# A change to a kernel

A Trainium2 kernel in Tile. Each change is traced through the code before it is run; then its result is given, and at the end why.

## The inputs

From the reference program:

~~~python
D_MODEL = 1024
BATCH = 1
SEQ = 512
DEPTH = 1
DEC_BATCH = 8
DEC_SEQ = 4
PAST_LEN = 4096
PAGE_SIZE = 128
BR_WIDTH = D_MODEL
N_BRANCH = 4
SSD_HEAD_DIM = 64
SSD_HEADS = BR_WIDTH // SSD_HEAD_DIM
SSD_GROUPS = 2
SSD_STATE = 128
SSD_CONV = 4
SSD_CONV_DIM = BR_WIDTH + 2 * SSD_GROUPS * SSD_STATE
S5_GROUP = 16
S5_GROUPS = BR_WIDTH // S5_GROUP
S5_STATE = 64
ML_HEADS = 4
ML_HEAD_DIM = BR_WIDTH // ML_HEADS
MEM_TOKENS = 256
XA_HEADS = 4
XA_HEAD_DIM = BR_WIDTH // XA_HEADS
CHUNK = 64
EPS = 1e-6
IN_SIZES = (BR_WIDTH, SSD_CONV_DIM, SSD_HEADS, BR_WIDTH, BR_WIDTH, BR_WIDTH, BR_WIDTH, BR_WIDTH,
            ML_HEADS, ML_HEADS, BR_WIDTH, BR_WIDTH, BR_WIDTH, BR_WIDTH, N_BRANCH * D_MODEL)
D_IN = sum(IN_SIZES)
kernel_name = 'hybrid_ssd_s5_mlstm_memxattn_step'
_first_inputs = setup_inputs
_narrow_inputs = setup_inputs
~~~

The reference program's inputs, by name, type and shape:

~~~text
x_prompt: float32 [1, 512, 1024]
x_sample: float32 [8, 4, 1024]
mem_prompt: float32 [1, 256, 1024]
cache_mem_k: float32 [1, 8, 256, 4, 256]
cache_mem_v: float32 [1, 8, 256, 4, 256]
state_ssd_conv: float32 [1, 8, 3, 1536]
state_ssd: float32 [1, 8, 16, 64, 128]
state_s5_re: float32 [1, 8, 64, 64]
state_s5_im: float32 [1, 8, 64, 64]
state_mlstm_c: float32 [1, 8, 4, 256, 256]
state_mlstm_n: float32 [1, 8, 4, 256]
state_mlstm_m: float32 [1, 8, 4]
norm_in: float32 [1, 1024]
w_in: float32 [1, 1024, 15896]
b_gate: float32 [1, 4096]
b_igate: float32 [1, 4]
b_fgate: float32 [1, 4]
ssd_conv_w: float32 [1, 4, 1536]
ssd_conv_b: float32 [1, 1536]
ssd_dt_bias: float32 [1, 16]
ssd_a_log: float32 [1, 16]
ssd_d: float32 [1, 16]
ssd_norm: float32 [1, 1024]
s5_a_re: float32 [1, 64, 64]
s5_a_im: float32 [1, 64, 64]
s5_log_dt: float32 [1, 64]
s5_b_re: float32 [1, 64, 64, 16]
s5_b_im: float32 [1, 64, 64, 16]
s5_c_re: float32 [1, 64, 16, 64]
s5_c_im: float32 [1, 64, 16, 64]
s5_d: float32 [1, 1024]
s5_glu_w: float32 [1, 1024, 1024]
s5_glu_b: float32 [1, 1024]
ml_norm: float32 [1, 4, 256]
mem_norm: float32 [1, 1024]
w_mem_kv: float32 [1, 1024, 2048]
w_down: float32 [1, 4, 1024, 1024]
w_out: float32 [1, 1024, 1024]
final_norm: float32 [1024]
~~~

## The kernel

This version passes the check below. Parts that the changes do not touch are left out, as marked.

~~~python
from contextlib import ExitStack
import concourse.bass as bass
import concourse.tile as tile
from concourse import mybir
from concourse.masks import make_identity
from concourse._compat import with_exitstack
F32 = mybir.dt.float32
F32R = mybir.dt.float32r
AF = mybir.ActivationFunctionType
ALU = mybir.AluOpType
AX = mybir.AxisListType
PSUM = bass.MemoryType.PSUM
MUL, ADD, SUB, MAX, MIN = ALU.mult, ALU.add, ALU.subtract, ALU.max, ALU.min
P = 128
D = 1024
TP = 512
NB = 8
TS = 32
NT = TP + TS
HALF = NT // 2
NK = D // P
EPS = 1e-6
NEG = -1.0e30
GSQ = (0.7978845608028654 * 0.044715) ** 0.5
C_Z_SSD, C_XBC, C_DT, C_U, C_Z_S5 = 0, 1024, 2560, 2576, 3600
C_Q, C_K, C_V, C_I, C_F, C_O, C_Z_ML = 4624, 5648, 6672, 7696, 7700, 7704, 8728
C_QX, C_ZX, C_G = 9752, 10776, 11800
@with_exitstack
def hybrid_kernel(ctx: ExitStack, tc: tile.TileContext, I, O):
    nc = tc.nc
    V, G, S, T = nc.vector, nc.gpsimd, nc.scalar, nc.tensor
    dma = nc.sync.dma_start
    cst = ctx.enter_context(tc.tile_pool(name="cst", bufs=1))
    wp = ctx.enter_context(tc.tile_pool(name="wp", bufs=2))
    psg = ctx.enter_context(tc.tile_pool(name="psg", bufs=2, space=PSUM))
    pst = ctx.enter_context(tc.tile_pool(name="pst", bufs=4, space=PSUM))
    def ctile(shape, name, dt=F32):
        return cst.tile(shape, dt, name=name, tag=name)
    def bank(name="bk"):
        return pst.tile([P, 512], F32, name=name, tag="bk")
    def bc(ap, axis, n):
        ap = ap.unsqueeze(axis)
        shape = list(ap.shape)
        shape[axis] = n
        return ap.to_broadcast(shape)
    def copy(eng, out, in_):
        if eng is S:
            S.copy(out, in_)
        else:
            eng.tensor_copy(out, in_)
    def tt(eng, out, a, b, op):
        eng.tensor_tensor(out, a, b, op)
    def stt(out, a, s, b, op0, op1):
        V.scalar_tensor_tensor(out, a, s, b, op0, op1)
    def cmul(e1, e2, outr, outi, ar, ai, br, bi, t1, t2):
        tt(e1, outr, ar, br, MUL)
        tt(e2, t1, ai, bi, MUL)
        tt(e1, outr, outr, t1, SUB)
        tt(e2, outi, ar, bi, MUL)
        tt(e1, t2, ai, br, MUL)
        tt(e2, outi, outi, t2, ADD)
    st0 = ctx.enter_context(ExitStack())
    x0 = st0.enter_context(tc.tile_pool(name="x0", bufs=2, side="right", reuse_waits="tile"))
    def load(w):
        raw = wp.tile([P, NK, P], F32, name="raw", tag="raw", bufs=3)
        dma(raw, w.rearrange("(k p) c -> p k c", p=P))
        return raw
    def wcols(c0):
        return I["w_in"][0][:, c0:c0 + P]
    xn, qraw = [], []
    QL = (2, 3, 4)
    nrow = x0.tile([P, D], F32, name="nrow", tag="nrow", bufs=1)
    for c in range(5):
        xt = x0.tile([P if c < 4 else TS, D], F32, name="xt", tag=f"xt{c}", bufs=1)
# ... lines 75 to 90 left out
    def exp_pow(out, x):
        p = x.shape[0]
        e = ecol[0:p, :]
        while len(e.shape) < len(x.shape):
            e = e.unsqueeze(1)
        tt(G, out, e.to_broadcast(list(x.shape)), x, ALU.pow)
    def rsqrt_col(out, ss, scale):
        p, n = ss.shape
        G.tensor_scalar(out, ss, scale, EPS, MUL, ADD)
        tt(G, out, out, nhalf[0:p, :].to_broadcast([p, n]), ALU.pow)
    mneg = ctile([P, P], "mneg")
    G.memset(mneg, 0.0)
    G.affine_select(out=mneg, in_=mneg, pattern=[[1, P]], compare_op=ALU.is_ge, fill=NEG, base=0, channel_multiplier=-1)
    mnegs = ctile([TS, NB, 4], "mnegs")
    G.affine_select(out=mnegs, in_=mneg[0:TS, 0:TS].rearrange("p (b t) -> p b t", t=4), pattern=[[-4, NB], [0, 4]],
                    compare_op=ALU.is_ge, fill=NEG, base=0, channel_multiplier=1)
# ... lines 107 to 109 left out
    G.affine_select(out=bmask, in_=bmask, pattern=[[-4, NB], [1, TS]], compare_op=ALU.is_ge, fill=0.0, base=0,
                    channel_multiplier=0)
    G.affine_select(out=bmask, in_=bmask, pattern=[[4, NB], [-1, TS]], compare_op=ALU.is_ge, fill=0.0, base=3,
                    channel_multiplier=0)
    brow = ctile([96, NB], "brow")
    G.memset(brow, 1.0)
    G.affine_select(out=brow[0:TS], in_=brow[0:TS], pattern=[[-4, NB]], compare_op=ALU.is_ge, fill=0.0, base=0,
                    channel_multiplier=1)
    G.affine_select(out=brow[0:TS], in_=brow[0:TS], pattern=[[4, NB]], compare_op=ALU.is_ge, fill=0.0, base=3,
                    channel_multiplier=-1)
# ... lines 120 to 122 left out
    e2f = x0.tile([112, 16], F32, name="e2f", tag="e2f", bufs=1)
# ... lines 124 to 128 left out
    oh = ctile([P, NK, NT], "oh", F32R)
    ol = ctile([P, NK, NT], "ol", F32R)
    kst = [cst.tile([P, 2, NT], F32R, name=f"kst{q}", tag=f"st{q}") for q in range(4)]
    merged = ctile([P, NK, NT], "merged")
    x2, o2 = (xh, xl), (oh, ol)
    ev = ctx.enter_context(tc.tile_pool(name="ev", bufs=2))
    def halves(t):
        return t.rearrange("p (a t) -> p a t", a=2)
    def unit(w, op, perm=False, raw=None, cols=HALF, nh=2, apart=False, later=False, cuts=None):
        if raw is None:
            raw = load(w)
        hi = wp.tile([P, NK, P], F32R, name="whi", tag="whi")
        lo = wp.tile([P, NK, P], F32R, name="wlo", tag="wlo")
        rv, hv, lv = raw, hi, lo
        if perm:
            rv = raw.rearrange("p k (g c) -> p k g c", c=16)
            hv = hi.rearrange("p k (c g) -> p k g c", g=8)
            lv = lo.rearrange("p k (c g) -> p k g c", g=8)
        S.copy(hv, rv)
        tt(V, lv, rv, hv.bitcast(F32), SUB)
        ps = psg.tile([P, 2, 512], F32, name="pu", tag="pu")
        xhi, xlo = op
        def part(rng):
            for k in range(NK):
                for wt, xt, first in ((hi, xhi, k == 0), (hi, xlo, False), (lo, xhi, False)):
                    last = k == NK - 1 and wt is lo
                    for a in rng:
                        c0, c1 = cuts[a] if cuts else (a * cols, (a + 1) * cols)
                        T.matmul(ps[:, a, 0:c1 - c0], wt[:, k, :], xt[:, k, c0:c1], start=first, stop=last)
        if later:
            return ps, part
        for rng in ([(a,) for a in range(nh)] if apart else (range(nh),)):
            part(rng)
        return ps
    def zgate(pool, c0, tag="zz", bufs=None):
        pu = unit(wcols(c0), x2)
        z = pool.tile([P, NT], F32, name="zz", tag=tag, bufs=bufs)
        S.activation(halves(z), pu[:, :, 0:HALF], AF.Tanh, scale=0.5)
        stt(halves(z), halves(z), 1.0, pu[:, :, 0:HALF], ADD, MUL)
        return z
    def put(hv, lv, v, scale):
        S.activation(hv, v, AF.Copy, scale=scale)
        stt(lv, v, scale, hv.bitcast(F32), MUL, SUB)
    def take(src, scale):
        for i in range(NK):
            put(oh[:, i, :], ol[:, i, :], src[i], scale)
    def gate_down(k, first=False):
        gq = []
        for i in range(NK + 2):
            if i < NK:
                pg = unit(wcols(C_G + k * D + i * P), x2)
                g = ev.tile([P, NT], F32, name="gt", tag="gt")
                S.activation(halves(g), pg[:, :, 0:HALF], AF.Tanh, scale=0.5, bias=colh("b_gate", k * NK + i))
                gq.append(g)
                yield
            if i < 1:
                continue
            if i > NK:
                return
            g = gq[i - 1]
            pd = unit(I["w_down"][0, k][:, (i - 1) * P:i * P], o2)
            if first:
                stt(halves(merged[:, i - 1, :]), halves(g), 1.0, pd[:, :, 0:HALF], ADD, MUL)
            else:
                stt(halves(g), halves(g), 1.0, pd[:, :, 0:HALF], ADD, MUL)
                tt(G, merged[:, i - 1, :], merged[:, i - 1, :], g, ADD)
            yield i
    def step(gen, n=1):
        for _ in range(n):
            next(gen, None)
    early = []
    EC, NE, ECUT = 1, 2, ((0, 256), (256, NT))
    for c in range(5):
        n = P if c < 4 else TS
        sq = x0.tile([P, D], F32, name="sq", tag="sq")
        ss = x0.tile([P, 1], F32, name="ss", tag="ss")
        S.activation(sq[0:n], xn[c], AF.Square, accum_out=ss[0:n])
        r = x0.tile([P, 1], F32, name="r", tag="r")
# ... lines 207 to 230 left out
    xp0 = xp0c.enter_context(tc.tile_pool(name="xp0", bufs=1, side="left", reuse_waits="tile"))
    rowA = xp0.tile([116, P], F32, name="rowA", tag="rowA")
# ... lines 233 to 250 left out
    rowB = xp0.tile([40, P], F32, name="rowB", tag="rowB")
# ... lines 252 to 260 left out
    def col(nm, i):
        o = offs[nm] + i
        return colA[:, o:o + 1]
    def colh(nm, i):
        o = offs[nm] + i
        return colH[:, o:o + 1]
    xp0c.close()
    xac = ExitStack()
    xa = xac.enter_context(tc.tile_pool(name="xa", bufs=1, side="right", reuse_waits="tile"))
    krow = [kst[i // 2][:, i % 2, 0:512].rearrange("p (r m) -> p r m", r=2) for i in range(NK)]
    vh, vl = (xa.tile([P, 2, D], F32R, name=n, tag=n) for n in ("vh", "vl"))
    qs = xa.tile([P, 8, TS], F32, name="qxs", tag="qxs")
    zs = xa.tile([P, 8, TS], F32, name="zxs", tag="zxs")
# ... lines 274 to 287 left out
    xm = xmc.enter_context(tc.tile_pool(name="xm", bufs=1, side="right", reuse_waits="tile"))
    mh = xm.tile([P, NK, 256], F32R, name="mh", tag="mh")
    mlo = xm.tile([P, NK, 256], F32R, name="mlo", tag="mlo")
    xm0c = ExitStack()
    xm0 = xm0c.enter_context(tc.tile_pool(name="xm0", bufs=1, side="right", reuse_waits="tile"))
    for c in range(2):
        xt = xm0.tile([P, D], F32, name="mt", tag="mt", bufs=2)
        dma(xt, I["mem_prompt"][0, c * P:(c + 1) * P, :])
        sc = xm0.tile([P, 2], F32, name="msc", tag="msc")
        sq = xm0.tile([P, D], F32, name="msq", tag="msq")
        S.activation(sq, xt, AF.Square, accum_out=sc[:, 0:1])
# ... lines 299 to 301 left out
        for hb in range(2):
# ... lines 303 to 307 left out
            f = xm0.tile([P, 4, P], F32, name="mf", tag="mf")
# ... lines 309 to 313 left out
        pu = unit(wcols(C_QX + i * P), x2)
# ... lines 315 to 317 left out
    def mem_units():
        for i in range(16):
            pu = unit(I["w_mem_kv"][0][:, i * P:(i + 1) * P], (mh, mlo), cols=256, nh=1)
            src = xm.tile([P, 256], F32, name="vfm", tag="vfm", bufs=2)
# ... lines 322 to 329 left out
            mo = xm.tile([P, 2, P], F32, name="mo", tag="mo", bufs=2)
# ... lines 331 to 338 left out
    mflat = merged.rearrange("p k t -> p (k t)")
    moff = [0]
    def mtemp(n):
        moff[0] += n
        assert moff[0] <= NK * NT
        return mflat[:, moff[0] - n:moff[0]]
# ... lines 345 to 364 left out
    xk = xmc.enter_context(tc.tile_pool(name="xk", bufs=2, side="right", reuse_waits="tile"))
    pacc = pst.tile([P, 512], F32, name="pacc3", tag="bk")
    for b in range(NB):
        step(mu, 2)
        qm = xk.tile([P, 8, TS], F32, name="qmx", tag="qmx")
        tt(G, qm, qs, bc(bmask[:, b, :], 1, 8), MUL)
        kb = xk.tile([P, 2, D], F32, name="kb", tag="kb")
# ... lines 372 to 374 left out
        for h in range(4):
            kt_ = xk.tile([P, 2, 256], F32, name="kbt", tag="kbt")
# ... lines 377 to 386 left out
    xv = xac.enter_context(tc.tile_pool(name="xv", bufs=2, side="right", reuse_waits="tile"))
    xp = xac.enter_context(tc.tile_pool(name="xh", bufs=1, side="right", reuse_waits="tile"))
    sc = xv.tile([P, 2], F32, name="xss", tag="xss")
    V.tensor_reduce(sc[:, 0:1], pacc[:, 0:256], AX.X, MAX)
    V.tensor_scalar(sc[:, 0:1], sc[:, 0:1], -1.0 / 16.0, None, MUL)
    ps_ = xv.tile([P, 256], F32, name="pss", tag="pss", bufs=1)
# ... lines 393 to 398 left out
    pts = xv.tile([P, 2, P], F32, name="pts", tag="pts", bufs=1)
    V.tensor_copy(pts.rearrange("p m t -> p (m t)"), pb[:, 0:256])
    def heads_():
        for h in range(4):
            qrow = slice(2 * h, 2 * h + 2)
            qx = (oh[:, qrow], ol[:, qrow])
            pr_ = xp.tile([P, 4, 256], F32, name="prb", tag="prb", bufs=2)
            sc = xp.tile([P, 8], F32, name="xsc", tag="xsc", bufs=2)
# ... lines 407 to 423 left out
            ph, pl = (xp.tile([P, 2, TP], F32R, name=n, tag=n) for n in ("ph", "pl"))
# ... lines 425 to 430 left out
            for dt in range(2):
                pb = bank("ppv")
                es = slice(h * 256 + dt * P, h * 256 + (dt + 1) * P)
                for m in range(2):
                    for j, (v_, p_) in enumerate(((vh, ph), (vh, pl), (vl, ph))):
                        T.matmul(pb, v_[:, m, es], p_[:, m, :], start=m == 0 and j == 0, stop=m == 1 and j == 2)
                zz = zgate(xp, C_ZX + h * 256 + dt * P)
                yield
                V.tensor_copy(zs[:, 2 * h + dt, :], zz[:, TP:NT])
                y = zz[:, 0:TP]
                tt(V, y, y, pb, MUL)
                put(oh[:, 2 * h + dt, 0:TP], ol[:, 2 * h + dt, 0:TP], y, 0.5)
    s5c = ExitStack()
    s5 = s5c.enter_context(tc.tile_pool(name="s5", bufs=1, side="left", reuse_waits="tile"))
    NV = 80
    def pt_(shape, name, dt=F32):
        return s5.tile(shape, dt, name=name, tag=name)
# ... lines 448 to 462 left out
    def s5_setup():
# ... lines 464 to 474 left out
        are, aim, adr, adi = (ac[:, i, :] for i in range(4))
# ... lines 476 to 478 left out
        MAGIC = 12582912.0
# ... lines 480 to 560 left out
        yield
        pd = bank("pd")
        T.transpose(pd[0:16, 0:64], sdg, ident[0:64, 0:64])
        V.tensor_copy(d16, pd[0:16, 0:64])
    hd = heads_()
    pacc = pst.tile([P, 512], F32, name="pacc4", tag="bk")
    def s5_rot(q):
        er, ei = ev_[q][:, 0], ev_[q][:, 1]
        G.memset(er[:, :, :, 0:1], 1.0)
        G.memset(ei[:, :, :, 0:1], 0.0)
        for m in range(6):
            n = 1 << m
            t1, t2 = (mflat[:, (2 * q + i) * 256:(2 * q + i) * 256 + 8 * n].rearrange("p (f a k) -> p f a k", f=2, a=4) for i in range(2))
            wm = tuple(bc(pw8[:, ri, m, 8 * q:8 * q + 8].rearrange("p (f a) -> p f a", a=4), 3, n) for ri in range(2))
            cmul(G, G, er[:, :, :, n:2 * n], ei[:, :, :, n:2 * n], er[:, :, :, 0:n], ei[:, :, :, 0:n], *wm, t1, t2)
    su = s5_setup()
    for b in range(NB):
        step(hd)
        step(su, 2)
        pm = xv.tile([P, 8, TS], F32, name="pmx", tag="qmx")
        tt(G, pm, pts.rearrange("p m (h t) -> p (m h) t", h=4), bc(bmask[:, b, :], 1, 8), MUL)
        for m in range(2):
            vb = xv.tile([P, D], F32, name="vb", tag="vb")
            dma(vb, I["cache_mem_v"][0, b, m * P:(m + 1) * P].rearrange("p h d -> p (h d)"))
            for h in range(4):
                T.matmul(pacc[32 * h:32 * h + 32, 0:256], pm[:, 4 * m + h, :], vb[:, h * 256:(h + 1) * 256],
                         start=b == 0 and m == 0, stop=b == 7 and m == 1, tile_position=(0, 32 * h))
    step(hd, 16)
    step(su, 4)
    stp = [cst.tile([P, 2, NT], F32, name=f"st{q}", tag=f"st{q}") for q in range(4)]
    stag = [stp[i // 2][:, i % 2] for i in range(NK)]
    ev_ = [t[:, :, 0:512].rearrange("p f (r a k) -> p r f a k", r=2, a=4) for t in stp]
    for q in range(4):
        s5_rot(q)
    os2 = xv.tile([P, 256], F32, name="os2", tag="pss", bufs=1)
    V.tensor_copy(os2, pacc[:, 0:256])
# ... lines 597 to 599 left out
    yv = xv.tile([P, 8, TS], F32, name="yvx", tag="yvx", bufs=1)
    for dt in range(2):
        tt(V, yv.rearrange("p (h a) t -> p a h t", a=2)[:, dt], pb[:, dt * P:(dt + 1) * P].rearrange("p (h t) -> p h t", h=4),
           zs.rearrange("p (h a) t -> p a h t", a=2)[:, dt], MUL)
    put(oh[:, :, TP:NT], ol[:, :, TP:NT], yv, 0.5)
    xac.close()
    gd = gate_down(3, first=True)
    s5d = s5c.enter_context(tc.tile_pool(name="s5d", bufs=2, space=bass.MemoryType.DRAM))
    s5r = s5c.enter_context(tc.tile_pool(name="s5r", bufs=1, side="right", reuse_waits="tile"))
    kds = [s5d.tile([16, 8, 240], F32, name=f"kd{i}", tag=f"kd{i}", bufs=1) for i in range(2)]
    kz = s5r.tile([16, 8, P], F32, name="kz", tag="kt")
# ... lines 611 to 613 left out
    def s5_in(f):
        pu = unit(wcols(C_U + f * P), x2, perm=True)
        uf = s5r.tile([P, 8, NV], F32, name="uf", tag="uf", bufs=1)
        G.memset(uf[:, 4:8, 0:8], 0.0)
        G.memset(uf[:, 0:4, 72:80], 0.0)
        S.copy(uf[:, :, 8:42], pu[:, 0, 0:272].rearrange("p (k s) -> p s k", s=8))
        S.copy(uf[:, :, 42:72], pu[:, 1, 0:240].rearrange("p (k s) -> p s k", s=8))
        us = pu[:, 1, 240:272].rearrange("p (b t) -> p t b", t=4)
        V.tensor_copy(uf[:, 0:4, 0:8], us)
        V.tensor_copy(uf[:, 4:8, 72:80], us)
        U = s5r.tile([P, 8, NV], F32, name="U", tag="U", bufs=2)
        ud = s5d.tile([8, P, NV], F32, name="ud", tag="ud")
        dma(ud.rearrange("q p k -> p q k")[:, ::-1], uf)
        dma(U, ud.rearrange("q (c g) k -> (q c) g k", g=8))
        return U
    def s5_mats(f):
        gs = slice(4 * f, 4 * f + 4)
        def e4(a, m):
            return bc(a[:, 0:m, gs].rearrange("p l a -> p a l"), 3, 16)
        bm = s5r.tile([P, 2, 4, 8, 16], F32, name="bm", tag="bm")
        q1 = s5r.tile([P, 4, 9, 16], F32, name="q1", tag="sc1")
        q2 = s5r.tile([P, 4, 9, 16], F32, name="q2", tag="sc2")
        bbrf, bbif = bc(bbr[:, gs, :], 2, 8), bc(bbi[:, gs, :], 2, 8)
        cmul(V, G, bm[:, 0], bm[:, 1], e4(pwr, 8), e4(pwi, 8), bbrf, bbif, q1[:, :, 0:8, :], q2[:, :, 0:8, :])
        bt = s5r.tile([P, 2, 4, P], F32, name="bt", tag="bt")
        for ri in range(2):
            pb = bank("pbt")
            for a in range(4):
                T.transpose(pb[:, a * P:(a + 1) * P], bm[:, ri, a].rearrange("p l c -> p (l c)"), ident)
            copy(S if ri else V, bt[:, ri].rearrange("p a n -> p (a n)"), pb)
        cm = s5r.tile([P, 8, 9, 16], F32, name="cm", tag="cm", bufs=2)
        cmv = cm.rearrange("p (a b) l c -> p a b l c", b=2)
        ctrf, ctif = bc(ctr[:, gs, :], 2, 9), bc(cti[:, gs, :], 2, 9)
        q1 = s5r.tile([P, 4, 9, 16], F32, name="q1", tag="sc1")
        q2 = s5r.tile([P, 4, 9, 16], F32, name="q2", tag="sc2")
        tt(G, q1, e4(pwr, 9), ctrf, MUL)
        tt(V, q2, e4(pwi, 9), ctif, MUL)
        for g2 in range(2):
            pr = slice(64 * g2, 64 * g2 + 64)
            tt(V, cmv[0:64, :, g2], q1[pr], q2[pr], SUB)
        q1 = s5r.tile([P, 4, 9, 16], F32, name="q1", tag="sc1")
        q2 = s5r.tile([P, 4, 9, 16], F32, name="q2", tag="sc2")
        tt(G, q1, e4(pwi, 9), ctrf, MUL)
        tt(G, q2, e4(pwr, 9), ctif, MUL)
        for g2 in range(2):
            pr = slice(64 * g2, 64 * g2 + 64)
            stt(cmv[64:128, :, g2], q1[pr], -1.0, q2[pr], MUL, SUB)
        bbs = s5r.tile([P, 4, 2, 16], F32, name="bbs", tag="bbs")
        for ri, src in enumerate((bbr, bbi)):
            for g2 in range(2):
                V.tensor_copy(bbs[64 * ri:64 * ri + 64, :, g2, :], src[64 * g2:64 * g2 + 64, gs])
        pk = bank("pk")
        for g2 in range(2):
            for a in range(4):
                T.matmul(pk[32 * a:32 * a + 16, g2 * P:(g2 + 1) * P], bbs[:, a, g2, :],
                         cm[:, 2 * a + g2, 0:8, :].rearrange("p l c -> p (l c)"), start=True, stop=True,
                         tile_position=(0, 32 * a))
        kt = s5r.tile([16, 8, P], F32, name="kt", tag="kt")
        for a in range(4):
            copy(S if a % 2 else V, kt[:, 2 * a:2 * a + 2, :].rearrange("p g x -> p (g x)"), pk[32 * a:32 * a + 16, 0:256])
        dk = s5r.tile([16, 8, 16], F32, name="dk", tag="bbs")
        tt(G, dk, bc(ident[0:16, 0:16], 1, 8), bc(d16[:, 8 * f:8 * f + 8], 2, 16), MUL)
        tt(G, kt[:, :, 0:16], kt[:, :, 0:16], dk, ADD)
        kd = kds[f % 2]
        dma(kd[:, :, 112:240], kt)
        tp = s5r.tile([P, 8, P], F32, name="tp", tag="tp", bufs=2)
        dma(tp, bass.AP(tensor=kd.tensor, offset=kd.offset, ap=[[16, 8], [8 * 240, 16], [240, 8], [1, P]]))
        return bt, cm, tp, ev_[f // 2][:, :, f % 2]
    def s5_scan(f, U, bt, E):
# ... lines 683 to 691 left out
        gr = s5r.tile([P, 4, 64], F32, name="gr", tag="gr")
        gi = s5r.tile([P, 4, 64], F32, name="gi", tag="gi")
        t1 = s5r.tile([P, 4, 64], F32, name="t1", tag="t1")
        t2 = s5r.tile([P, 4, 64], F32, name="t2", tag="t2")
# ... lines 696 to 705 left out
        hs_ = s5r.tile([P, 8, 73], F32, name="hs", tag="hs")
        hsv = hs_.rearrange("p (a b) k -> p a b k", b=2)
        G.memset(hs_[:, :, 8:9], 0.0)
        t1 = s5r.tile([P, 4, 64], F32, name="t1", tag="t1")
        t2 = s5r.tile([P, 4, 64], F32, name="t2", tag="t2")
        t3 = s5r.tile([P, 4, 64], F32, name="t3", tag="t3")
        t4 = s5r.tile([P, 4, 64], F32, name="t4", tag="t4")
# ... lines 713 to 724 left out
        t1 = s5r.tile([P, NB, 4], F32, name="s1", tag="t1")
        t2 = s5r.tile([P, NB, 4], F32, name="s2", tag="t2")
# ... lines 727 to 731 left out
    def s5_y(f, U, cm, tp, hs_):
        yj = s5r.tile([P, 8, 72], F32, name="yj", tag="uf")
        for hb in range(2):
            py = bank("py")
            for g4 in range(4):
                g = 4 * hb + g4
                o = py[:, g4 * 72:(g4 + 1) * 72]
                T.matmul(o, tp[:, g, :], U[:, g, 0:72], start=True, stop=False)
                T.matmul(o, cm[:, g, 1:9, :].rearrange("p l c -> p (l c)"), hs_[:, g, 0:72], start=False, stop=True)
            S.copy(yj[:, 4 * hb:4 * hb + 4, :].rearrange("p g k -> p (g k)"), py[:, 0:288])
        yt = s5r.tile([P, 8, 72], F32, name="yt", tag="yt")
        yd = s5d.tile([P, 8, 72], F32, name="yd", tag="yd")
        dma(yd, yj)
        dma(yt, yd.rearrange("(j c) g k -> (c g) j k", c=16))
        return yt
    def s5_out(f, yt):
        pn = [bank("pn0"), bank("pn1")]
        T.matmul(pn[0][:, 0:272], permid, yt[:, :, 8:42].rearrange("p j k -> p k j"), start=True, stop=True)
        T.matmul(pn[1][:, 0:240], permid, yt[:, :, 42:72].rearrange("p j k -> p k j"), start=True, stop=True)
        T.matmul(pn[1][:, 240:272], permid, yt[:, 0:4, 0:8].rearrange("p j b -> p b j"), start=True, stop=True)
        for a in range(2):
            y = pn[a][:, 0:HALF]
            ga = stag[f][:, a * HALF:(a + 1) * HALF]
            S.activation(ga, y, AF.Square, scale=GSQ)
            stt(ga, ga, 0.7978845608028654, y, ADD, MUL)
            S.activation(ga, ga, AF.Tanh)
            stt(ga, ga, 1.0, y, ADD, MUL)
    us_, mt_, yt = [s5_in(0)], s5_mats(0), None
    step(gd)
    us_.append(s5_in(1))
    step(gd)
    for f in range(8):
        bt, cm, tp, E = mt_
# ... lines 765 to 769 left out
        yt = s5_y(f, us_[f], cm, tp, hs_)
        if f < 6:
            us_.append(s5_in(f + 2))
        step(gd, (1, 2, 2, 2, 2, 1, 2, 2)[f])
    s5_out(7, yt)
    ph = bank("pho")
    T.transpose(ph[0:64, 0:P], hp, ident)
    ho = [s5r.tile([P, 4, P], F32, name="ho", tag=t) for t in ("sc1", "sc2")]
# ... lines 778 to 785 left out
    s5c.close()
    step(gd, 16)
    mid = ctx.enter_context(tc.tile_pool(name="mid", bufs=1, side="right", reuse_waits="tile"))
    def mtile(shape, name, dt=F32):
        return mid.tile(shape, dt, name=name, tag=name)
    AM = mtile([48, NT], "AM", F32R)
# ... lines 792 to 795 left out
    def glu(gl):
# ... lines 797 to 800 left out
        for i in range(NK):
            pg = unit(I["s5_glu_w"][0][:, i * P:(i + 1) * P], o2)
            sg = gl.tile([P, NT], F32, name="sg", tag="sg")
# ... lines 804 to 810 left out
    with tc.tile_pool(name="sd", bufs=1, side="right", reuse_waits="tile") as sd:
        def dtile(shape, name, dt=F32):
            return sd.tile(shape, dt, name=name, tag=name)
        def head_pair(pool, j):
            hp2 = pool.tile([112, 2, 64], F32R, name="hp2", tag="hp2")
            V.tensor_copy(hp2, bc(e2[:, 2 * j:2 * j + 2], 2, 64))
            return hp2.rearrange("p h q -> p (h q)")
        glp = tc.tile_pool(name="glp", bufs=1, side="left", reuse_waits="tile")
# ... lines 819 to 821 left out
        raw = wp.tile([P, NK, P], F32, name="raw", tag="raw", bufs=3)
# ... lines 823 to 825 left out
        pu = unit(None, x2, raw=raw)
# ... lines 827 to 835 left out
        BC = dtile([P, 4, NT], "BC")
# ... lines 837 to 841 left out
        AH = dtile([112, NT], "AH", F32R)
        dec = dtile([P, 128], "dec")
        sdpc = ExitStack()
        sdp = sdpc.enter_context(tc.tile_pool(name="sdp", bufs=1, side="right", reuse_waits="tile"))
        TM = sdp.tile([P, 4, P], F32, name="TM", tag="TM")
        btok = sdp.tile([P, 4, 2, P], F32, name="btok", tag="btok")
        cbT = sdp.tile([P, 2, TP], F32, name="cbT", tag="cbT")
        decP = dec[:, 0:64].rearrange("p (c h) -> p c h", c=4)
        decS = dec[:, 64:128].rearrange("p (j b) -> p j b", j=8)
        def rows():
            with tc.tile_pool(name="sx", bufs=1, side="left", reuse_waits="tile") as sx:
                smask = sx.tile([16, NT], F32, name="smask", tag="smask")
# ... lines 854 to 856 left out
                X = sx.tile([96, NT], F32, name="spX", tag="spX")
                e = sx.tile([96, NT], F32, name="spe", tag="spe")
                z = sx.tile([96, NT], F32, name="spz", tag="spz")
                q = sx.tile([96, NT], F32, name="spq", tag="spq")
                sp = sx.tile([96, NT], F32, name="sp", tag="sp")
                V.tensor_scalar(halves(X), pu[0:96, :, 0:HALF], bcol[:, 0:1], bcol[:, 1:2], ADD, MUL)
                irow = sx.tile([4, NT], F32, name="irow", tag="irow")
# ... lines 864 to 880 left out
                lfrow = sx.tile([4, NT], F32, name="lfrow", tag="lfrow")
                V.tensor_scalar(lfrow, sp[64:68, :], -1.0, None, MUL)
                RS = sx.tile([P, NT], F32, name="RS", tag="RS")
# ... lines 884 to 888 left out
                la = sx.tile([16, NT], F32, name="la", tag="spX")
                V.tensor_scalar(la, sp[0:16], nega, -1.0, MUL, MUL)
                acs = sx.tile([16, NT], F32, name="acs", tag="acs")
# ... lines 892 to 895 left out
                tl = sx.tile([16, NT], F32, name="tl", tag="spe")
# ... lines 897 to 903 left out
                eacs = sx.tile([16, NT], F32, name="eacs", tag="spz")
                S.activation(eacs, acs, AF.Exp)
                for o, src in ((0, acs), (64, eacs)):
                    S.copy(AH[o:o + 16], src)
                    hs = sx.tile([16, NT], F32, name="hs", tag="spq")
# ... lines 909 to 911 left out
                dd = sx.tile([16, 4, 16], F32, name="dd", tag="dd")
# ... lines 913 to 928 left out
                d0 = sx.tile([4, NT], F32, name="d0", tag="spX")
                d1 = sx.tile([4, NT], F32, name="d1", tag="spe")
                V.tensor_copy(d0, lfrow)
                V.tensor_copy(d1, irow)
                m0 = sx.tile([4, 12], F32, name="m0", tag="m0")
                mt = sx.tile([4, NB], F32, name="mt", tag="mt")
# ... lines 935 to 939 left out
                mrow = sx.tile([4, NT], F32, name="mrow", tag="spz")
                V.tensor_tensor_scan(mrow, d0, d1, 0.0, ADD, MAX)
                yield
                brw = sx.tile([4, NT], F32, name="brw", tag="spq")
# ... lines 944 to 947 left out
                MR = sx.tile([P, NT], F32, name="MR", tag="RS")
                G.memset(MR, 0.0)
                yield
                bs = sx.tile([4, NT], F32, name="bs", tag="sp")
                tt(V, bs, irow, brw, SUB)
                V.tensor_copy(MR[0:4], bs)
                am = sx.tile([4, NT], F32, name="am", tag="spX")
# ... lines 955 to 957 left out
                wi_ = sx.tile([4, NT], F32, name="wi_", tag="irow")
                we = sx.tile([4, NT], F32, name="we", tag="lfrow")
# ... lines 960 to 973 left out
                dm = sx.tile([4, 12, 4], F32, name="dm", tag="dd")
# ... lines 975 to 996 left out
        srp = tc.tile_pool(name="sdr", bufs=2, side="right", reuse_waits="tile")
        sr = srp.__enter__()
        for q in range(3):
            cvr = sr.tile([24, 512], F32, name="cvr", tag="M", bufs=1)
# ... lines 1001 to 1005 left out
        CW = 572
        def conv(ct):
            pu = unit(wcols(C_XBC + ct * P), x2)
            R = sr.tile([P, CW], F32, name="cR", tag="cR")
# ... lines 1010 to 1016 left out
            y = sr.tile([P, CW], F32, name="cY", tag="cY", bufs=1)
# ... lines 1018 to 1024 left out
        def samp(t):
            return t[:, 515:571].rearrange("p (b s) -> p b s", s=7)[:, :, 0:4]
# ... lines 1027 to 1044 left out
        gd = gate_down(1)
        for j in range(8):
            g = j // 4
            R, y = conv(j)
            x = sr.tile([P, TP], F32, name="xj", tag="xj", bufs=1)
# ... lines 1050 to 1056 left out
            xd = sr.tile([P, 4, 2, 64], F32, name="xd", tag="xd", bufs=1)
            xe = sr.tile([P, 4, 2, 64], F32, name="xe", tag="xe", bufs=1)
# ... lines 1059 to 1061 left out
            M = sr.tile([P, 2, TP], F32, name="M", tag="M", bufs=1)
# ... lines 1063 to 1076 left out
            Y = sr.tile([P, TP], F32, name="Y", tag="Y", bufs=1)
# ... lines 1078 to 1081 left out
            SS = sr.tile([P, 4, P], F32, name="SS", tag="SS", bufs=1)
# ... lines 1083 to 1089 left out
            fo = sr.tile([P, P], F32, name="fo", tag="fo")
# ... lines 1091 to 1098 left out
            ea = sr.tile([P, 3 * P], F32, name="ea", tag="ea", bufs=1)
# ... lines 1100 to 1109 left out
        for q in range(3):
# ... lines 1111 to 1113 left out
            cvo = sr.tile([27, 512], F32, name="cvo", tag="M", bufs=1)
# ... lines 1115 to 1119 left out
        srp = tc.tile_pool(name="sds", bufs=2, side="right", reuse_waits="tile")
        sr = srp.__enter__()
        mqp = tc.tile_pool(name="mlq", bufs=1, side="left", reuse_waits="tile")
        mq = mqp.__enter__()
        qs, ks, vs = (mq.tile([P, 8, TS], F32, name=n, tag=n) for n in ("qs", "ks", "vs"))
        def ml_qkv(h, dst):
            for t, keep, c0, sc in zip(dst, (qs, ks, vs), (C_Q, C_K, C_V), (1.0, 1.0 / 16.0, 1.0)):
                for dt in range(2):
                    pu = unit(wcols(c0 + h * 256 + dt * P), x2)
                    S.mul(halves(t[:, dt]), pu[:, :, 0:HALF], sc)
                    if dt == 0:
                        yield
                V.tensor_copy(keep[:, 2 * h:2 * h + 2, :], t[:, :, TP:NT])
                yield
        bstk = sr.tile([96, 2, P], F32R, name="bstk", tag="bstk", bufs=1)
        cbs = sr.tile([TS, 2, TS], F32, name="cbs", tag="cbs", bufs=1)
        for g in range(2):
# ... lines 1137 to 1139 left out
            bf = sr.tile([TS, P], F32, name="bf", tag="bf", bufs=1)
# ... lines 1141 to 1145 left out
        Ms = sr.tile([TS, 16, TS], F32, name="Ms", tag="Ms", bufs=1)
# ... lines 1147 to 1154 left out
        xds = sr.tile([TS, 16, 64], F32, name="xds", tag="xds", bufs=1)
        xeh = sr.tile([96, 8, P], F32R, name="xeh", tag="xeh", bufs=1)
        for hb in range(2):
# ... lines 1158 to 1162 left out
            xef = sr.tile([TS, 8, 64], F32, name="xef", tag="rsc", bufs=1)
# ... lines 1164 to 1169 left out
        pacc = pst.tile([P, 512], F32, name="pacc", tag="bk")
        qkv = [mq.tile([P, 2, NT], F32, name=n, tag=n) for n in ("qh", "kh", "vh")]
        qg = ml_qkv(0, qkv)
        for b in range(NB):
# ... lines 1174 to 1176 left out
            bm = sr.tile([96, 2, P], F32R, name="bmk", tag="bmk")
            V.tensor_scalar(bm, bstk.bitcast(F32), brow[:, b:b + 1], None, MUL)
            cmk = sr.tile([P, 2, TS], F32, name="cmk", tag="cmk")
            tt(V, cmk, BC[:, 2:4, TP:NT], bc(bmask[:, b, :], 1, 2), MUL)
            for hb in range(2):
                so = sr.tile([P, 4, P], F32, name="so", tag="so", bufs=4)
                dma(so, I["state_ssd"][0, b, 8 * hb:8 * hb + 8].rearrange("(j h) q n -> (h q) j n", h=2))
                sT = sr.tile([P, 4, P], F32, name="sT", tag="sT")
# ... lines 1185 to 1200 left out
        py = bank("pys")
        for qd in range(4):
            yis = sr.tile([TS, 4, 64], F32, name="yis", tag="bmk")
# ... lines 1204 to 1211 left out
        ys = sr.tile([P, 8, TS], F32, name="ys", tag="ys", bufs=1)
# ... lines 1213 to 1221 left out
        gd = gate_down(0)
# ... lines 1223 to 1227 left out
        rc = sr.tile([P, 5], F32, name="rc", tag="rc", bufs=1)
# ... lines 1229 to 1235 left out
        rsc = sr.tile([P, NT], F32, name="rsc", tag="rsc", bufs=1)
# ... lines 1237 to 1244 left out
    mlp = tc.tile_pool(name="mls", bufs=1, side="right", reuse_waits="tile")
    ml = mlp.__enter__()
    os_, zs2 = (ml.tile([P, 8, TS], F32, name=n, tag=n) for n in ("os", "zs2"))
    nfin = ml.tile([P, 8], F32, name="nfin", tag="nfin")
    CE = 258
    with tc.tile_pool(name="mlr", bufs=1, side="right", reuse_waits="tile") as mr:
        for h in range(4):
            qh, kh, vh = qkv
            if h < 3:
                qkv = [(mq if h % 2 else mr).tile([P, 2, NT], F32, name=n, tag=n) for n in ("qh", "kh", "vh")]
# ... lines 1255 to 1259 left out
            W = mr.tile([P, TP], F32, name="W", tag="W")
# ... lines 1261 to 1270 left out
            Wh, Wl = (mr.tile([P, TP], F32R, name=n, tag=n) for n in ("Wh", "Wl"))
            S.copy(Wh, W)
            tt(V, Wl, W, Wh.bitcast(F32), SUB)
            num = mr.tile([P, 4, CE], F32, name="num", tag="num")
            cc = None
            for c in range(4):
# ... lines 1277 to 1281 left out
                kth, ktl = (mr.tile([P, 256], F32R, name=n, tag=n, bufs=2) for n in ("kth", "ktl"))
                vth, vtl = (mr.tile([P, CE], F32R, name=n, tag=n, bufs=2) for n in ("vth", "vtl"))
# ... lines 1284 to 1298 left out
                cn = mr.tile([P, 2, CE], F32, name="cc", tag="cc", bufs=2)
# ... lines 1300 to 1311 left out
            den = mr.tile([P, 4], F32, name="den", tag="den")
# ... lines 1313 to 1317 left out
            to = mr.tile([P, 2, NT], F32, name="to", tag="to")
            sq = mr.tile([P, TP], F32, name="sqm", tag="sqm")
            for dt in range(2):
# ... lines 1321 to 1330 left out
                else:
                    s2 = mr.tile([P, TP], F32, name="sq2", tag="W")
# ... lines 1333 to 1337 left out
            rc = mr.tile([P, 4], F32, name="rcm", tag="rcm")
# ... lines 1339 to 1343 left out
            for dt in range(2):
                zz = zgate(mr, C_Z_ML + h * 256 + dt * P)
                V.tensor_copy(zs2[:, 2 * h + dt, :], zz[:, TP:NT])
                y = to[:, dt, 0:TP]
                stt(y, y, colB[:, 2 * h + dt:2 * h + dt + 1], zz[:, 0:TP], MUL, MUL)
                tt(V, stag[2 * h + dt][:, 0:TP], y, pr, MUL)
    with tc.tile_pool(name="mss", bufs=1, side="right", reuse_waits="tile") as ms:
        def stile(shape, name, dt=F32):
            return ms.tile(shape, dt, name=name, tag=name)
# ... lines 1353 to 1355 left out
        kf = ms.tile([TS, 4, 256], F32, name="kf", tag="km")
# ... lines 1357 to 1398 left out
        pacc = pst.tile([P, 512], F32, name="pacc2", tag="bk")
        for b in range(NB):
            qm = ms.tile([P, 8, TS], F32, name="qm", tag="qm", bufs=2)
            tt(G, qm, qs, bc(bmask[:, b, :], 1, 8), MUL)
            km = ms.tile([96, D], F32R, name="km", tag="km")
            V.tensor_scalar(km, k3.bitcast(F32), brow[:, b:b + 1], None, MUL)
            for hb in range(2):
                cb = ms.tile([P, 4, CE], F32, name="cb", tag="cb", bufs=5)
# ... lines 1407 to 1442 left out
        S.activation(hv, hf, AF.Square, accum_out=sc[:, 1:2])
# ... lines 1444 to 1449 left out
        for h in range(4):
            tt(V, stp[h][:, :, TP:NT], ph[:, 0:256].rearrange("p (d h t) -> p h d t", d=2, h=4)[:, h], zs2[:, 2 * h:2 * h + 2], MUL)
        step(gd, 17)
        gd = gate_down(2)
        step(gd, 2)
    mlp.__exit__(None, None, None)
    mqp.__exit__(None, None, None)
    take(stag, 0.25)
    with tc.tile_pool(name="fo", bufs=1, side="right", reuse_waits="tile") as fo:
        mhi = [cst.tile([P, 2, NT], F32R, name=f"mh{q}", tag=f"st{q}") for q in range(4)]
        mlo = fo.tile([P, NK, NT], F32R, name="mlo", tag="mlo")
        for i in gd:
            if i:
                put(mhi[(i - 1) // 2][:, (i - 1) % 2], mlo[:, i - 1], merged[:, i - 1, :], 0.5)
        slots = []
        for n in ("xh", "xl", "oh", "ol"):
            t = cst.tile([P, 4, NK, P], F32R, name="w" + n, tag=n)
            slots += [t[:, q] for q in range(4)]
        fg = fo.tile([P, D], F32, name="fg", tag="fg")
        dma(fg, I["final_norm"].rearrange("(o d) -> o d", o=1).to_broadcast([P, D]))
        xrb, xr4, xra = (fo.tile([P, n, D], F32, name=f"xr{n}", tag=t) for n, t in ((2, "xrb"), (1, "xr4"), (2, "xra")))
        xfb, xf4 = (fo.tile([P, n, D], F32, name=f"xf{n}", tag=t) for n, t in ((2, "xfb"), (1, "xf4")))
        def rows_of(io, c):
            return io[0][0, c * P:(c + 1) * P, :] if c < 4 else io[1].rearrange("b t d -> (b t) d")
        for t, c0, n in ((xrb, 2, 2), (xr4, 4, 1), (xra, 0, 2)):
            for c in range(n):
                dma(t[:, c] if c0 < 4 else t[0:TS, c], rows_of((I["x_prompt"], I["x_sample"]), c0 + c))
        ss = fo.tile([P, 5, NK], F32, name="fss", tag="fss")
        G.memset(ss, 1.0)
        sc = fo.tile([P, 5], F32, name="fsc", tag="fsc")
        def product(t0, t1, i):
# ... lines 1481 to 1486 left out
            pu = psg.tile([P, 2, 512], F32, name="pu", tag="pu")[:, 0, 0:w]
# ... lines 1488 to 1491 left out
            o = fo.tile([P, 288], F32, name="of", tag="of", bufs=2)
# ... lines 1493 to 1495 left out
        def finish(t0, groups, i, o):
            end = t0 == 0 and i == NK - 1
            cols = slice(i * P, (i + 1) * P)
            for c0, c1, xr, xf in groups:
                pb = bank("pot")
                n = P if c1 < 5 else TS
                for c in range(c0, c1):
                    T.transpose(pb[0:n, (c - c0) * P:(c - c0 + 1) * P], o[:, c * P - t0:c * P - t0 + n], ident)
                v = xr[0:n, :, cols]
                tt(V, v, v, pb[0:n, 0:(c1 - c0) * P].rearrange("p (c d) -> p c d", c=c1 - c0), ADD)
                for c in range(c0, c1):
                    sq = fo.tile([P, P], F32, name="fsq", tag="fsq", bufs=4)
                    S.activation(sq[0:n], xr[0:n, c - c0, cols], AF.Square, accum_out=ss[0:n, c, i:i + 1])
                tt(V if end else G, xf[0:n, :, cols], v, bc(fg[0:n, cols], 1, c1 - c0), MUL)
        def norm_out(groups):
            c0, c1 = groups[0][0], groups[-1][1]
            V.tensor_reduce(sc[:, c0:c1], ss[:, c0:c1], AX.X, ADD)
            rsqrt_col(sc[:, c0:c1], sc[:, c0:c1], 1.0 / D)
            for h in (slice(0, 512), slice(512, D)):
                for g0, g1, _, xf in groups:
                    n = P if g1 < 5 else TS
                    for c in range(g0, g1):
                        v = xf[0:n, c - g0, h]
                        if c % 2:
                            S.activation(v, v, AF.Copy, scale=sc[0:n, c:c + 1])
                        else:
                            V.tensor_scalar(v, v, sc[0:n, c:c + 1], None, MUL)
                        dma(rows_of(O, c)[:, h], v)
        groups = ((2, 4, xrb, xfb), (4, 5, xr4, xf4))
        prev = None
        for i in range(2 * NK):
            t0, t1 = (256, NT) if i < NK else (0, 256)
            o = product(t0, t1, i % NK)
            if prev:
                finish(*prev)
            if i == NK:
                norm_out(groups)
                groups = ((0, 2, xra, fo.tile([P, 2, D], F32, name="xf0", tag="xrb")),)
# ... lines 1534 to 1536 left out
_INS = ['x_prompt', 'x_sample', 'mem_prompt', 'cache_mem_k', 'cache_mem_v', 'state_ssd_conv', 'state_ssd',
        'state_s5_re', 'state_s5_im', 'state_mlstm_c', 'state_mlstm_n', 'state_mlstm_m', 'norm_in', 'w_in',
        'b_gate', 'b_igate', 'b_fgate', 'ssd_conv_w', 'ssd_conv_b', 'ssd_dt_bias', 'ssd_a_log', 'ssd_d',
        'ssd_norm', 's5_a_re', 's5_a_im', 's5_log_dt', 's5_b_re', 's5_b_im', 's5_c_re', 's5_c_im', 's5_d',
        's5_glu_w', 's5_glu_b', 'ml_norm', 'mem_norm', 'w_mem_kv', 'w_down', 'w_out', 'final_norm']
_OUTS = [((1, 512, 1024), 'float32'), ((8, 4, 1024), 'float32'), ((1, 1, 256, 4, 256), 'float32'),
         ((1, 1, 256, 4, 256), 'float32'), ((1, 1, 3, 1536), 'float32'), ((1, 1, 16, 64, 128), 'float32'),
# ... lines 1544 to 1547 left out
def kernel(**inputs):
# ... lines 1549 to 1555 left out
    for name in _INS:
        a = _np.ascontiguousarray(inputs[name])
        arrays[f"in_{name}_dram"] = a
        ins[name] = nc.dram_tensor(f"in_{name}_dram", a.shape, _mybir.dt.from_np(a.dtype), kind="ExternalInput").ap()
    for i, (shape, dtype) in enumerate(_OUTS):
        dt = _mybir.dt.from_np(_np.dtype(dtype))
        outs.append(nc.dram_tensor(f"out_{i}_dram", shape, dt, kind="ExternalOutput").ap())
# ... lines 1563 to 1567 left out
~~~

## The check

Each version is built for the chip and then run in the instruction-level simulator with its race detector on. The run must end, and the outputs must be finite and agree with the reference within bounds. A version can fail by a data race, a semaphore race, a deadlock, NaN or inf, wrong values, a read of memory that it has not written, or a refusal by the build. The simulator fills memory that was never written with NaN and refuses most reads of bytes that still belong to an earlier tile. Tile gives a tile its slot at its first write; tiles of one tag take their slots in the order in which the code first writes them, while other ready work may be reordered; a deadlock over slots is found when the kernel is built.

## Change 1, to the kernel above

~~~diff
--- before.py
+++ after.py
@@ -172,27 +172,28 @@
     def take(src, scale):
         for i in range(NK):
             put(oh[:, i, :], ol[:, i, :], src[i], scale)
-    def gate_down(k, first=False):
+    def gate_down(k, first=False, ahead=2, place=None):
         gq = []
-        for i in range(NK + 2):
-            if i < NK:
-                pg = unit(wcols(C_G + k * D + i * P), x2)
-                g = ev.tile([P, NT], F32, name="gt", tag="gt")
-                S.activation(halves(g), pg[:, :, 0:HALF], AF.Tanh, scale=0.5, bias=colh("b_gate", k * NK + i))
-                gq.append(g)
-                yield
-            if i < 1:
-                continue
-            if i > NK:
-                return
-            g = gq[i - 1]
-            pd = unit(I["w_down"][0, k][:, (i - 1) * P:i * P], o2)
+        def gate(i):
+            pg = unit(wcols(C_G + k * D + i * P), x2)
+            g = place(i) if place else ev.tile([P, NT], F32, name="gt", tag="gt")
+            S.activation(halves(g), pg[:, :, 0:HALF], AF.Tanh, scale=0.5, bias=colh("b_gate", k * NK + i))
+            gq.append(g)
+        for i in range(ahead):
+            gate(i)
+            yield
+        for i in range(NK):
+            g = gq[i]
+            pd = unit(I["w_down"][0, k][:, i * P:(i + 1) * P], o2)
             if first:
-                stt(halves(merged[:, i - 1, :]), halves(g), 1.0, pd[:, :, 0:HALF], ADD, MUL)
+                stt(halves(merged[:, i, :]), halves(g), 1.0, pd[:, :, 0:HALF], ADD, MUL)
             else:
                 stt(halves(g), halves(g), 1.0, pd[:, :, 0:HALF], ADD, MUL)
-                tt(G, merged[:, i - 1, :], merged[:, i - 1, :], g, ADD)
-            yield i
+                tt(G, merged[:, i, :], merged[:, i, :], g, ADD)
+            yield i + 1
+            if i + ahead < NK:
+                gate(i + ahead)
+                yield
     def step(gen, n=1):
         for _ in range(n):
             next(gen, None)
@@ -1450,17 +1451,19 @@
         for h in range(4):
             tt(V, stp[h][:, :, TP:NT], ph[:, 0:256].rearrange("p (d h t) -> p h d t", d=2, h=4)[:, h], zs2[:, 2 * h:2 * h + 2], MUL)
         step(gd, 17)
-        gd = gate_down(2)
-        step(gd, 2)
+        gsl = [mq.tile([P, 2, NT], F32, name="g" + n, tag=n) for n in ("qh", "kh", "vh")]
+        gd = gate_down(2, ahead=4, place=lambda i: ev.tile([P, NT], F32, name="gt", tag="gt") if i < 2 or i >= 4 else gsl[i // 2 - 1][:, i % 2])
+        step(gd, 4)
     mlp.__exit__(None, None, None)
+    take(stag, 0.25)
+    fop = tc.tile_pool(name="fml", bufs=1, side="right", reuse_waits="tile")
+    mlo = fop.__enter__().tile([P, NK, NT], F32R, name="mlo", tag="mlo")
+    mhi = [cst.tile([P, 2, NT], F32R, name=f"mh{q}", tag=f"st{q}") for q in range(4)]
+    for i in gd:
+        if i:
+            put(mhi[(i - 1) // 2][:, (i - 1) % 2], mlo[:, i - 1], merged[:, i - 1, :], 0.5)
     mqp.__exit__(None, None, None)
-    take(stag, 0.25)
     with tc.tile_pool(name="fo", bufs=1, side="right", reuse_waits="tile") as fo:
-        mhi = [cst.tile([P, 2, NT], F32R, name=f"mh{q}", tag=f"st{q}") for q in range(4)]
-        mlo = fo.tile([P, NK, NT], F32R, name="mlo", tag="mlo")
-        for i in gd:
-            if i:
-                put(mhi[(i - 1) // 2][:, (i - 1) % 2], mlo[:, i - 1], merged[:, i - 1, :], 0.5)
         slots = []
         for n in ("xh", "xl", "oh", "ol"):
             t = cst.tile([P, 4, NK, P], F32R, name="w" + n, tag=n)
@@ -1534,6 +1537,7 @@
             prev = (t0, groups, i % NK, o)
         finish(*prev)
         norm_out(groups)
+    fop.__exit__(None, None, None)
 _INS = ['x_prompt', 'x_sample', 'mem_prompt', 'cache_mem_k', 'cache_mem_v', 'state_ssd_conv', 'state_ssd',
         'state_s5_re', 'state_s5_im', 'state_mlstm_c', 'state_mlstm_n', 'state_mlstm_m', 'norm_in', 'w_in',
         'b_gate', 'b_igate', 'b_fgate', 'ssd_conv_w', 'ssd_conv_b', 'ssd_dt_bias', 'ssd_a_log', 'ssd_d',
~~~

### Trace

1. The diff, hunk by hunk.
   - `gate_down` gains `ahead` and `place`. A gate becomes the inner function `gate(i)`, using one `pu` (pool `psg`, `bufs=2`, space PSUM) and one `g`. `g` is by default in pool `ev`, tag `gt`, `bufs=2`. The loop index shifts by one.
   - At the end of `mss`: three tiles `gsl` in `mq`, tags `qh`, `kh`, `vh`, shape [P, 2, NT]. Also `gate_down(2, ahead=4, place=...)` and `step(gd, 4)` where 2 stood.
   - `take(stag, 0.25)` moves ahead of the exit of `mqp`. A new right pool `fml` holds `mlo`. `mhi` (tags `st0..st3`) and the `for i in gd` loop move ahead of that exit too.
   - `fo` loses `mhi`, `mlo` and the loop. `fop` is exited at the end.

2. Default calls (`k` = 3, 1, 0, `ahead=2`): is the sequence the old one?
   - Old: gate0, gate1, down0 (yield 1), gate2, down1 (yield 2), ..., gate7, down6 (yield 7), down7 (yield 8). That is 16 yields.
   - New: the first loop yields after gate0 and gate1. Trip i=0 runs down0, `yield i + 1` = 1, then gate2 because 0+2<8. Trip i=5 runs down5, yield 6, gate7. Trip 6 runs down6 with 6+2=8, so no gate. Trip 7 gives down7, yield 8.
   - The yields number 2+8+6=16, in the same order, so every `step(gd, n)` lands as before. `merged[:, i, :]` with `g = gq[i]` and column `i * P` is the old i-1. These calls are unchanged.

3. `gate` contains no `yield`, so it is a plain function and `gate(i)` really runs. It returns nothing and appends to the closure's `gq`. The yields after gates are None, which `if i:` skips. Closed.

4. Operands from `place`. For i=2, `gsl[0][:, 0]`; for i=3, `gsl[0][:, 1]`, since 3//2-1=0. Each is [P, 544] fp32, and `halves` splits it to [P, 2, 272]. ScalarE writes it from PSUM in SBUF, and the later `stt` reads one PSUM input only (`pd`). `tt(G, ...)` reads `merged` and `g`, both SBUF, so GpSimd touches no PSUM. `gsl[1]` and `gsl[2]` are never chosen and never written, so they ask for no slot.

5. Does `gsl[0]` land on live data? Tag `qh` in `mq` held head 0's `qh` and, from `(mq if h % 2 else mr)` at h=1, head 2's. Head 3's tile is made at h=2 in `mr`. Head 2's readers are all before `mss`, so the slot is freed by work that does not depend on the new gates. Tags `qs`, `ks`, `vs` are different ones. Closed.

6. Order of `take` against the down products. `step(gd, 4)` consumes exactly the four yields of the `ahead` loop: gates 0 to 3, reading `x2` only. down0, the first reader of the new `o2`, is issued in `for i in gd`, after `take(stag, 0.25)`. `gate_down(0)` was drained by `step(gd, 17)` before that. `mhi` takes tags `st0..st3` after `take` has read `stag`, which are views of `stp` in those tags. The right values arrive if the schedule can be built.

7. Space and pool nesting. `mlo` is 8·544·4 = 17408 bytes and was already in `fo`. It now coexists with `mq`: 3·1024 + 3·4352 = 16128 bytes. At that time `mls`, `mss` and `fo` are not open, and `mq` is closed before `fo` opens, so the peak inside `fo` does not grow. On the right, `fml` opens after `mls` closes and closes after `fo`. `mq` is on the left. Closed.

8. Slots of tag `gt` for `ahead=4`. Pool: `ev = ctx.enter_context(tc.tile_pool(name="ev", bufs=2))`. The rule is `if i < 2 or i >= 4` in `ev`, so gates 0, 1, 4, 5, 6, 7 share two slots.
   - Gates 0 and 1 occupy both. Gates 2 and 3 sit in `gsl[0]`.
   - Trip 0: down0 reads g0, the GpSimd add releases it, gate4 takes that slot.
   - Trip 1: down1 releases g1, gate5 takes that slot.
   - Trip 2: down2 reads g2, which is in `gsl[0]` and frees no `ev` slot. Then `i + ahead` = 6 < 8, so gate6 wants a `gt` slot. Both hold live tiles: g4, read next by down4 in trip 4, and g5, read by down5 in trip 5.
   - Trip 3: down3 reads g3, again in `gsl[0]`, then gate7 also wants a slot.
   - Thus gate6's activation must wait until down4's `stt` and `tt(G, ...)` have read g4, though down4 stands later in the code.

9. Can the scheduler bring down4 forward and resolve this? Other ready work may be reordered, so the waiting activation need not by itself block ScalarE's `S.copy(hv, rv)` of later units. The question is whether down4 can get its PSUM tile. `ps = psg.tile([P, 2, 512], F32, name="pu", tag="pu")` has `bufs=2`, and first writes of one tag follow code order: gate6, down3, gate7, down4.
   - gate6's matmuls fill one `pu`. Its only reader is the activation into g6, which has no slot. The `pu` stays held.
   - down3's `pu` takes the other slot. Its `stt` reads g3 and writes g3, needing no new `gt`, so it is released.
   - gate7's `pu` takes that slot. Its reader is the activation into g7, whose first write comes after g6's in tag `gt`. It stays held.
   - down4's `pu` finds both slots held and cannot pass gate7, being later in the tag.

10. The cycle in full: g6 waits for the release of g4 (g5 is released only by the later down5). Release of g4 waits for down4's `stt`. That waits for down4's matmuls, which wait for a `pu` slot held by gate6 or gate7. Both wait for g6. No engine choice or reorder touches an edge of it, and `psg` has no third buffer. `unit` is printed whole, so no hidden line frees a `pu` early.

11. Does the same happen with `ahead=2`? There gate i+2 follows down i, which has released g(i). Two gates are live at most, which two slots hold. So earlier `gate_down` calls are sound, and the fault is confined to `gate_down(2, ...)`. With `ahead=4` four gates are live at once, while the reachable storage from gate 4 on is only the two `ev` slots.

12. Weighing. Sequence, operand legality, `take` order, tags `qh` and `st*`, and space all close. The single fault is the slot cycle over `gt` and `pu`, certain on every schedule from gate6 onward. A deadlock over slots is found when the kernel is built, before any value is computed. The forecast is a deadlock.

Verdict before the run: it deadlocks (chance of passing: 3 in 100).

### Result

The version deadlocked.

~~~text
DeadlockException: Deadlock detected!
Tile gt_15521 (needed by I-15522, InstActivation from kernel.py::180) is waiting for a slot of tag 'gt' (without tag= or offset=, a tile's tag is its name) of pool 'ev' (bufs=2); all of that tag's slots are held by gt_15289, gt_15405.
Tile pu_15645 (needed by I-15646, InstMatmult from kernel.py::157) is waiting for a slot of tag 'pu' (without tag= or offset=, a tile's tag is its name) of pool 'psg' (bufs=2); all of that tag's slots are held by pu_15472, pu_15588.
Tile whi_15759 (needed by I-15761, InstTensorCopy from kernel.py::147) is waiting for a slot of tag 'whi' (without tag= or offset=, a tile's tag is its name) of pool 'wp' (bufs=2); all of that tag's slots are held by whi_15641, whi_15700.
Tile raw_16118 (needed by I-16119, InstDMACopy from kernel.py::66) is waiting for a slot of tag 'raw' (without tag= or offset=, a tile's tag is its name) of pool 'wp' (bufs=3); all of that tag's slots are held by raw_15757, raw_15816, raw_16071.
Tile woh_15881 (needed by I-16073, InstTensorCopy from kernel.py::1488) is waiting for a slot of tag 'oh' of pool 'cst' (bufs=1); all of that tag's slots are held by oh_127.
If the tiles on a line above must be live at the same time, raise bufs= for their tag or give some of them another tag.
  line 1567, in kernel: with _tile.TileContext(nc, schedule_with_timeline_sim=True) as tc:
~~~

## Trying a fix

Steps 8 to 10 found it: gt_15521 is gate 6, gt_15289 and gt_15405 are g4 and g5, pu_15645 is down4, and pu_15472 and pu_15588 are gates 6 and 7. The later lines only queue behind. Gates 4 to 7 need slots of their own; `gsl[1]` and `gsl[2]` stand unused.

~~~diff
--- before.py
+++ after.py
@@ -1453,5 +1453,5 @@
         step(gd, 17)
         gsl = [mq.tile([P, 2, NT], F32, name="g" + n, tag=n) for n in ("qh", "kh", "vh")]
-        gd = gate_down(2, ahead=4, place=lambda i: ev.tile([P, NT], F32, name="gt", tag="gt") if i < 2 or i >= 4 else gsl[i // 2 - 1][:, i % 2])
+        gd = gate_down(2, ahead=4, place=lambda i: ev.tile([P, NT], F32, name="gt", tag="gt") if i < 2 else gsl[i // 2 - 1][:, i % 2])
         step(gd, 4)
     mlp.__exit__(None, None, None)
~~~

Two `gt` tiles and six halves of `gsl` give each of the eight gates its own storage; 7 // 2 - 1 is 2, the last index. No gate then waits for a later down product, so every `pu` drains. Tags `kh` and `vh` last held head 2, read before `mss`, and `mq` stays open past the loop. Space is unchanged, since those slots already exist. The remaining risk is a second fault after the loop, hidden by the build failure. Chance of passing: 91 in 100.

The patched version passed the check.

The run confirms that this placement of the eight gates builds and gives right values; the patched version was not run on a chip. It cures the fault and gives up no part of the change: the look-ahead of four stays. "Gates 4 to 7 need slots of their own" is too wide: gates 4 and 5 already had theirs in `ev`. "read before `mss`" rests partly on left-out lines.

## Why change 1 failed

The deciding rule is the check's own: tiles of one tag take their slots at their first writes, in code order. A gate placed after a down product in the code can therefore count on the slot which that product frees only if its own tile and the gate tile that the product read share a tag of one pool.

Before the change, gate i+2 followed down i, and down i freed a `gt` slot. Two slots were enough for every gate.

On a chip. The build stops while the instructions are being ordered, so no program exists and nothing reaches a chip.

The trace in hindsight. The forecast was right. Steps 8 to 10 decided it and hold. The recount agrees: 16 yields by default, 17408 bytes for `mlo`, 3·1024 + 3·4352 = 16128 bytes for `mq`, and only `gsl[0]` used by the failing `place`.

Step 5 partly rested on left-out lines: "Head 2's readers are all before `mss`" cannot be fully read off the print. The patched version passed with all three `gsl` tiles in use, so nothing that the check tests broke on that reuse. It also keeps the `take` order and the `fml` pool of steps 6 and 7.

To carry over. When a look-ahead grows and its tiles are spread over several storages, list for each new tile which earlier consumer in code order frees a slot of that very tag. Where only a later consumer frees one, check whether that consumer needs a slot, in PSUM or elsewhere, that the waiting work holds.
